# A change to a kernel

A Trainium2 kernel in Tile. Each change is traced through the code before it is run; then its result is given, and at the end why.

## The inputs

From the reference program:

~~~python
D_MODEL = 1024
BATCH = 1
SEQ = 256
DEPTH = 2
N_HEADS = 16
HEAD_DIM = D_MODEL // N_HEADS
D_FF = 4 * D_MODEL
N_MIXERS = 2
N_A_LAYERS = (DEPTH + 1) // 2
N_B_LAYERS = DEPTH // 2
NUM_BUCKETS = 32
MAX_DISTANCE = 128
MOBA_BLOCK = 256
MOBA_TOPK = 3
MOBA_Q_CHUNK = 64
DSA_Q_LORA = 256
DSA_KV_LORA = 256
IDX_HEADS = 8
IDX_DIM = 64
DSA_TOPK_MAX = 256
DSA_Q_CHUNK = 128
DSA_IN_DIM = DSA_Q_LORA + DSA_KV_LORA + IDX_DIM + IDX_HEADS
EPS = 1e-6
NEG = -1e30
CHUNK = 64
Q_BLOCK = 128
NORM_EPS = 1e-6
NEG_INF = -1e30
N_EVEN = (DEPTH + 1) // 2
N_ODD = DEPTH // 2
RWKV_HEAD_DIM = 64
RWKV_WIDTH = D_MODEL // 2
RWKV_HEADS = RWKV_WIDTH // RWKV_HEAD_DIM
DECAY_LORA = 64
ICLR_LORA = 64
GATE_LORA = 160
RWKV_GN_EPS = 1e-5 * RWKV_HEAD_DIM
RWKV_SPLITS = (RWKV_WIDTH, 2 * RWKV_WIDTH, 3 * RWKV_WIDTH,
               3 * RWKV_WIDTH + DECAY_LORA, 3 * RWKV_WIDTH + DECAY_LORA + ICLR_LORA)
RWKV_COLS = 3 * RWKV_WIDTH + DECAY_LORA + ICLR_LORA + GATE_LORA
S5_GROUP = 16
def setup_inputs(seed=0):
    out = dict(first_inputs(seed))
    for name, value in second_inputs(seed + 1).items():
        if name != "x":
            out[name + "_2"] = value
    return out
def setup_inputs(seed=0):
    import zlib
    import numpy as np
    out = dict(_drawn_inputs(seed))
    spreads = {}
    factors = {'norm_xattn_2': 8.0,
     'norm_mem_2': 7.368,
     'xa_q_gain_2': 8.0,
     'xa_k_gain_2': 8.0,
     'rw_k_k_2': 2.722,
     'rw_ln_w_2': 5.502,
     'rw_ln_b_2': 3.686,
     's5_lam_re_2': 200.0,
     's5_b_glu_2': 8.0,
     'da_q_gain_2': 4.968,
     'da_k_gain_2': 5.774,
     'da_lam_q1_2': 8.0,
     'da_lam_q2_2': 2.897,
     'da_lam_k2_2': 3.914,
     'da_sub_gain_2': 3.243,
     'moe_b_router_2': 86.545}
    for name, (base, spread) in spreads.items():
        noise = np.random.default_rng([zlib.crc32(name.encode()), seed]).standard_normal(out[name].shape)
        drawn = base * np.exp(spread * noise) if base else spread * noise
        out[name] = jnp.asarray(drawn.astype(out[name].dtype))
    for name, factor in factors.items():
        out[name] = (out[name] * factor).astype(out[name].dtype)
    return out
~~~

## The kernel

This version passes the check below. Parts that the changes do not touch are left out, as marked.

~~~python
import math
from contextlib import ExitStack
import numpy as np
import concourse.bass as bass
import concourse.tile as tile
from concourse import mybir
F32 = mybir.dt.float32
F32R = mybir.dt.float32r
BF16 = mybir.dt.bfloat16
I32 = mybir.dt.int32
U8 = mybir.dt.uint8
AF = mybir.ActivationFunctionType
OP = mybir.AluOpType
AX = mybir.AxisListType
PSUM = bass.MemoryType.PSUM
# ... lines 16 to 22 stand in the diff
    k, n = w.shape
    return np.ascontiguousarray(w.reshape(k // (128 * kt), kt, 128, n).transpose(0, 2, 1, 3)).reshape(k // (128 * kt), 128, kt * n)
def colv(v):
    return np.ascontiguousarray(np.asarray(v).reshape(-1, 128).T)
# ... lines 27 to 34 left out
def constants():
# ... lines 36 to 46 left out
    mt = np.zeros((7, 128, 128), np.float32)
    for n in range(7):
        b = 1 << n
        mt[n] = (i // (2 * b) == j // (2 * b)) & (i // b % 2 == 1) & (j // b % 2 == 0)
# ... lines 51 to 56 left out
    e8 = np.arange(8)
# ... lines 58 to 72 left out
def host(inp):
# ... lines 74 to 76 left out
    cols = []
# ... lines 78 to 95 left out
    at, parts, where = 0, [], {}
    for n, v in cols:
        p = colv(v)
        where[n] = (at, p.shape[1])
        at += p.shape[1]
        parts.append(p)
    a["cols"] = np.ascontiguousarray(np.concatenate(parts, 1))
    a["rel_bias"] = g["rel_bias"]
    wq = g["moba_w_qkv"][0]
    a["moba_qk"] = t_a(wq[:, :2048])
    a["moba_v"] = t_d(wq[:, 2048:])
# ... lines 107 to 116 stand in the diff
    a["mem"] = g["mem_2"].reshape(2, 128, 1024)
    for i in range(2):
# ... lines 119 to 125 stand in the diff
        w = g[f"moe_w_{n}_2"][0]
        a["moe_" + n] = np.ascontiguousarray(w.reshape(8, 2, 4, 128, 7, 512).transpose(0, 4, 1, 3, 2, 5)).reshape(112, 128, 2048)
    w = g["moe_w_down_2"][0]
# ... lines 129 to 135 stand in the diff
    a["s5_c"] = np.stack([dup(g[f"s5_c_{n}_2"][0].transpose(2, 0, 1)) for n in ("re", "im")], 1)
# ... lines 137 to 143 stand in the diff
    a["ff_g"], a["ff_u"] = t_a(g["ff_w_gate_2"][0]), t_a(g["ff_w_up_2"][0])
    a["ff_d"] = t_d(g["ff_w_down_2"][0])
    w = g["da_w_qkv_2"][0]
    for i, n in enumerate("qkv"):
        a["da_" + n] = t_d(w[:, i * 1024:(i + 1) * 1024])
    a["da_o"] = t_d(g["da_w_o_2"][0])
    a["da_lam"] = np.stack([g[f"da_lam_{n}_2"][0] for n in ("q1", "q2", "k1", "k2")]).reshape(1, 256)
    for i in range(2):
        a[f"mlp_up{i}"] = t_a(g["mlp_w_up"][i])
        a[f"mlp_dn{i}"] = t_d(g["mlp_w_down"][i])
    return a, where
class Net:
    def __init__(self, tc, a, where, es):
        self.tc, self.nc, self.a, self.where = tc, tc.nc, a, where
        p = lambda name, bufs, **k: es.enter_context(tc.tile_pool(name=name, bufs=bufs, **k))
        self.con = p("con", 1)
        self.wp = p("wp", 3)
        self.xp = p("xp", 2)
        self.xt_es = es.enter_context(ExitStack())
        self.sm = p("sm", 3)
        self.ps = p("ps", 4, space=PSUM)
        self.dr = p("dr", 1, space=DRAM)
        self.xtp = self.xt_es.enter_context(tc.tile_pool(name="xt", bufs=2))
        nc = self.nc
        self.ident = self.con.tile([128, 128], F32, name="ident")
        nc.sync.dma_start(self.ident, a["c_ident"])
        nc_cols = a["cols"].shape[1]
        self.cols = self.con.tile([128, nc_cols], F32, name="cols")
        nc.scalar.dma_start(self.cols, a["cols"])
        self.mhalf = self.con.tile([128, 16], F32, name="mhalf")
        nc.vector.memset(self.mhalf, -0.5)
    def col(self, name, i=0, n=1):
        o, _ = self.where[name]
        return self.cols[:, o + i:o + i + n]
    def phase(self, name):
        self.ph = self.tc.tile_pool(name=name, bufs=2)
        return self.ph
    def w(self, src, n=2048):
# ... lines 182 to 192 stand in the diff
        return self.ps.tile([128, 512], F32, name="pt")
    def mm3(self, out, l, r, first, last):
        mm = self.nc.tensor.matmul
        mm(out, l[0], r[0], start=first, stop=False)
        mm(out, l[0], r[1], start=False, stop=False)
        mm(out, l[1], r[0], start=False, stop=last)
    def rstd(self, ss, n, eps, width=2):
        nc = self.nc
        v = self.sm.tile([128, width], F32, name="rstd_v")
# ... lines 202 to 205 left out
    def split(self, ps, hi, lo, scale=None):
        nc = self.nc
        if scale is None:
            nc.scalar.copy(hi, ps)
            nc.vector.tensor_tensor(lo, ps, hi.bitcast(F32), op=OP.subtract)
        else:
            nc.scalar.activation(hi, ps, AF.Copy, scale=scale)
            nc.vector.scalar_tensor_tensor(lo, ps, scale, hi.bitcast(F32), op0=OP.mult, op1=OP.subtract)
    def rms(self, xs, eps=1e-6):
# ... lines 215 to 223 left out
    def norm_t(self, xs, gname, perm=False):
        xn = self.rms(xs)
        hi = self.xtp.tile([128, 8, 256], F32R, name="xhi")
        lo = self.xtp.tile([128, 8, 256], F32R, name="xlo")
        for k2 in range(4):
            p = self.pt()
            for j in range(2):
                k = 2 * k2 + j
                for t in range(2):
# ... lines 233 to 235 left out
                    self.nc.tensor.transpose(o, xn[t][:, k * 128:(k + 1) * 128], self.ident)
            for j in range(2):
                k = 2 * k2 + j
                self.split(p[:, j * 256:j * 256 + 256], hi[:, k], lo[:, k], self.col(gname, k))
        return hi, lo
# ... lines 241 to 251 stand in the diff
    def step_d(self, acc, xt, src, kbase, first, last, kt=2):
        w = self.w(src)
        for k in range(kt):
            for t in range(2):
# ... lines 256 to 262 stand in the diff
        for u in range(n):
            self.step_d(acc, xt, src[u], 2 * u, u == 0, u == n - 1)
        return acc
# ... lines 266 to 292 left out
    def heads16(self, qt, kt, v, mask=None):
# ... lines 294 to 296 left out
        for hp in range(8):
            po = self.pt()
            for hh in range(2):
# ... lines 300 to 304 left out
                L = self.ph.tile([128, 384], F32, name="L")
# ... lines 306 to 309 left out
                P, _ = self.softmax(L, [(0, 128), (128, 256)])
# ... lines 311 to 320 left out
    def softmax(self, L, groups, scaled=True):
# ... lines 322 to 325 left out
        P = self.ph.tile([128, L.shape[1]], F32, name="P")
# ... lines 327 to 336 left out
    def moba(self, xs):
        nc, a = self.nc, self.a
        xt = self.norm_t(xs, "ln_attn0")
        acc = self.proj_d(xt, a["moba_v"])
# ... lines 341 to 348 left out
        at = lambda z: (lambda h: z[(h % 2) * 64:(h % 2) * 64 + 64, h // 2])
        o = self.heads16(at(q), at(k), v)
        return self.residual(xs, self.proj_d(o, a["moba_o"]))
    def dsa(self, xs):
        nc, a, ph = self.nc, self.a, self.ph
        xt = self.norm_t(xs, "ln_attn1")
        acc = [self.acc() for _ in range(2)]
        for u in range(2):
# ... lines 357 to 363 stand in the diff
        for t in range(2):
            o = pi[:, t * 72:t * 72 + 72]
            for k in range(8):
                for j, q in enumerate(xt):
# ... lines 368 to 382 left out
        for j, g in enumerate(("dsa_g_q", "dsa_g_kv")):
            hi = ph.tile([128, 2, 256], F32R, name=f"chi{j}", bufs=1)
            lo = ph.tile([128, 2, 256], F32R, name=f"clo{j}", bufs=1)
# ... lines 386 to 395 left out
        k2 = ph.tile([128, 2, 128], F32, name="k2", bufs=1)
# ... lines 397 to 437 left out
        self.small_a(self.w(a["dsa_uk"]), ckv, 1024, lambda m, p, n: nc.vector.tensor_copy(k[:, m:m + n], p))
        acc = self.open_d()
        self.step_d(acc, ckv, a["dsa_uv"], 0, True, True)
        v = self.token_major(acc)
        at = lambda z: (lambda h: z[(h % 2) * 64:(h % 2) * 64 + 64, h // 2])
        o = self.heads16(at(q), at(k), v, mask)
        return self.residual(xs, self.proj_d(o, a["dsa_o"]))
    def small_a(self, w, xt, n, put):
        for m in range(0, n // 128, 2):
# ... lines 447 to 454 stand in the diff
        for t in range(2):
            y = self.ph.tile([128, 1024], F32, name=f"{name}{t}", bufs=1)
            for c in range(2):
                self.nc.vector.tensor_copy(y[:, c * 512:c * 512 + 512], acc[t][c])
            v.append(y)
        return v
    def mlp(self, xs, i):
# ... lines 462 to 478 stand in the diff
        for t in range(2):
            y = self.xp.tile([128, 1024], F32, name="x", bufs=3)
            self.nc.sync.dma_start(y, self.a["x"][t])
            xs.append(y)
# ... lines 483 to 495 left out
        self.nc.vector.tensor_scalar(t, self.col(name, 0, n), by, None, op0=OP.mult)
# ... lines 497 to 511 left out
    def xattn_kv(self, l):
        nc, a, ph = self.nc, self.a, self.ph
# ... lines 514 to 518 left out
        mt = self.norm_t(ms, f"norm_mem{l}")
# ... lines 520 to 522 left out
    def normed_t(self, acc, gain, name):
        nc, ph = self.nc, self.ph
        y = [ph.tile([128, 1024], F32, name="hn") for _ in range(2)]
        self.head_norm(acc, 256, y)
        hi = ph.tile([128, 8, 256], F32R, name=name + "hi", bufs=1)
        lo = ph.tile([128, 8, 256], F32R, name=name + "lo", bufs=1)
# ... lines 529 to 539 left out
    def xattn(self, xs, l, kv):
        nc, a, ph = self.nc, self.a, self.ph
        xt = self.norm_t(xs, f"norm_xattn{l}")
# ... lines 543 to 546 left out
        for h in range(4):
# ... lines 548 to 551 left out
            P, _ = self.softmax(ps, [(0, 256), (256, 256)])
# ... lines 553 to 563 left out
            self.split(po, f(ohi), f(olo))
        return self.residual(xs, self.proj_d((ohi, olo), a[f"xa_o{l}"]))
    def swiglu(self, xs):
        nc, a, ph = self.nc, self.a, self.ph
# ... lines 568 to 576 stand in the diff
            nc.vector.tensor_tensor(z, s, pu, op=OP.mult)
            hi = ph.tile([128, 2, 256], F32R, name="hhi")
# ... lines 579 to 584 stand in the diff
        l_init = 0.8 - 0.6 * math.exp(-0.3 * 1)
        lv = ph.tile([128, 4, 64], F32, name="lv", bufs=1)
# ... lines 587 to 589 left out
        ls = sm.tile([128, 2], F32, name="ls")
        nc.vector.tensor_reduce(ls, lp, axis=AX.X, op=OP.add)
        le = sm.tile([128, 2], F32, name="le")
# ... lines 593 to 598 left out
        xt = self.norm_t(xs, "norm_mix1")
# ... lines 600 to 614 left out
        for h in range(8):
            Ps = []
            for c in range(2):
# ... lines 618 to 621 left out
                L = ph.tile([128, 384], F32, name="L")
# ... lines 623 to 645 left out
        hi = self.xtp.tile([128, 8, 256], F32R, name="xhi")
        lo = self.xtp.tile([128, 8, 256], F32R, name="xlo")
# ... lines 648 to 655 left out
    def rwkv_in(self, xt, out, tmp):
        nc, a = self.nc, self.a
        names = ["r", "r", "k", "k", "v", "v", "l", "g2"]
        for u in range(8):
            mt = 2 if u < 7 else 1
            if u < 7:
                p = self.proj_a(xt, a["rw_in"][u])
                n = 128
            else:
                w = self.w(a["rw_gd"], 256)
# ... lines 666 to 672 stand in the diff
                nc.scalar.copy(z[0:n, m, 1:257].rearrange("p (c q h) -> p c q h", h=2, q=4), p[0:n, m * 256:m * 256 + 256].rearrange("p (h q c) -> p c q h", h=2, q=4))
            v = z[0:n, 0:mt, 1:257]
            dz = tmp.tile([128, 2, 256], F32, name="dz")
            nc.vector.tensor_tensor(dz[0:n, 0:mt], z[0:n, 0:mt, 0:256], v, op=OP.subtract)
            o = out[names[u]]
            b = 2 * (u % 2) if u < 6 else 0
            for m in range(mt):
                nc.vector.scalar_tensor_tensor(o[0:n, b + m], dz[0:n, m], self.col("rw_mu", 2 * u + m)[0:n], v[:, m], op0=OP.mult, op1=OP.add)
    def rwkv(self, xt, put):
        nc, a, sm, tc = self.nc, self.a, self.sm, self.tc
        mm, tt, ts, stt = nc.tensor.matmul, nc.vector.tensor_tensor, nc.vector.tensor_scalar, nc.vector.scalar_tensor_tensor
# ... lines 684 to 689 left out
        with tc.tile_pool(name="rwm", bufs=1) as pm:
# ... lines 691 to 700 left out
        with tc.tile_pool(name="rwb", bufs=1) as pb:
            r, v, sig = big("r", pb), big("v", pb), big("sig", pb)
            with tc.tile_pool(name="rwa", bufs=1) as pa:
# ... lines 704 to 708 left out
                with tc.tile_pool(name="rwi", bufs=2) as pi:
# ... lines 710 to 728 left out
            with tc.tile_pool(name="rwc", bufs=1) as pc:
# ... lines 730 to 777 left out
        kt, be = k, av
# ... lines 779 to 784 left out
        with tc.tile_pool(name="rwd", bufs=1) as ph:
            self.rwkv_core(ph, AR, kt, be, vt, ktt, btt, fac, mk, lv, lvt, blk, bonus, gv, put)
    def loaded(self, pool, shape, name, src, dt=F32):
        t = pool.tile(shape, dt, name=name, bufs=1)
        self.nc.sync.dma_start(t, src)
        return t
    def rwkv_core(self, ph, AR, kt, be, vt, ktt, btt, fac, mk, lv, lvt, blk, bonus, gv, put):
        nc = self.nc
        mm, tt, ts, stt = nc.tensor.matmul, nc.vector.tensor_tensor, nc.vector.tensor_scalar, nc.vector.scalar_tensor_tensor
# ... lines 794 to 892 left out
        tt, ts, stt = nc.vector.tensor_tensor, nc.vector.tensor_scalar, nc.vector.scalar_tensor_tensor
# ... lines 894 to 905 left out
        ts(q, q, 1.0, None, op0=OP.add)
        e = t("e", I32)
        ts(e, k, 127.0, 8388608.0, op0=OP.add, op1=OP.mult)
        tt(out, q, e.bitcast(F32), op=OP.mult)
# ... lines 910 to 912 left out
        ts, stt = nc.vector.tensor_scalar, nc.vector.scalar_tensor_tensor
# ... lines 914 to 931 left out
        tt = (eng or self.nc.vector).tensor_tensor
# ... lines 933 to 935 left out
        tt(t1, x[0], y[0], op=OP.mult)
        tt(t2, x[1], y[1], op=OP.mult)
        tt(t3, x[0], y[1], op=OP.mult)
        tt(t4, x[1], y[0], op=OP.mult)
        tt(o[0], t1, t2, op=OP.subtract)
        tt(o[1], t3, t4, op=OP.add)
    def s5_pre(self):
        nc, a, tc = self.nc, self.a, self.tc
        tt, ts, stt = nc.vector.tensor_tensor, nc.vector.tensor_scalar, nc.vector.scalar_tensor_tensor
# ... lines 945 to 948 left out
        with tc.tile_pool(name="s5p", bufs=1) as p:
# ... lines 950 to 1027 left out
            with tc.tile_pool(name="s5q", bufs=2) as pq:
# ... lines 1029 to 1062 left out
    def s5(self, xt, put):
        nc, a, tc, ph = self.nc, self.a, self.tc, self.ph
        tt, ts, stt, mm = nc.vector.tensor_tensor, nc.vector.tensor_scalar, nc.vector.scalar_tensor_tensor, nc.tensor.matmul
        fl = lambda z: z.rearrange("p g n -> p (g n)")
        tab = [self.loaded(ph, [128, 1024], f"tab{i}", self.dR[i]) for i in range(3)]
        co, si, rho = tab
        sw = self.loaded(ph, [128, 128], "sw", a["c_swap"])
        acc = [self.acc() for _ in range(2)]
        for u in range(2):
            w = self.w(a["s5_in"][u])
# ... lines 1073 to 1079 stand in the diff
        U = ph.tile([128, 32, 32], F32, name="U")
        nc.vector.transpose(fl(U), ui.rearrange("p g h j -> p (g h j)"))
        X = ph.tile([128, 1024], F32, name="X")
# ... lines 1083 to 1126 left out
        hi = ph.tile([128, 4, 256], F32R, name="yhi")
        lo = ph.tile([128, 4, 256], F32R, name="ylo")
        order = lambda z: z.rearrange("p (c q h) -> p h q c", h=2, q=4)
        for m in range(4):
            ps = self.pt()
            for h in range(2):
                nc.tensor.transpose(ps[:, h * 128:h * 128 + 128], yt[:, h, 8 * m:8 * m + 8].rearrange("p g j -> p (g j)"), self.ident)
            for h in range(2):
                nc.scalar.copy(order(yf[:, m])[:, h], ps[:, h * 128:h * 128 + 128].rearrange("p (q c) -> p q c", q=4))
            self.split(yf[:, m], hi[:, m], lo[:, m])
        w = self.w(a["s5_glu"])
        for m in range(0, 4, 2):
            ps = self.pt()
# ... lines 1140 to 1147 stand in the diff
    def hybrid(self, xs):
        nc, tc = self.nc, self.tc
        f4 = lambda z: z.rearrange("p a b -> p (a b)")
        xt = self.norm_t(xs, "norm_mix0", True)
        hi = self.xtp.tile([128, 8, 256], F32R, name="xhi")
        lo = self.xtp.tile([128, 8, 256], F32R, name="xlo")
        def put(base):
            def f(g, z):
                o = slice(base + 2 * g, base + 2 * g + 2)
                self.split(f4(z), f4(hi[:, o]), f4(lo[:, o]))
            return f
        with tc.tile_pool(name="rw", bufs=1) as self.ph:
            self.rwkv(xt, put(0))
        with tc.tile_pool(name="s5", bufs=1) as self.ph:
            mark("s5_main")
# ... lines 1163 to 1170 stand in the diff
        br = self.loaded(ph, [128, 8], "br", a["moe_b"].to_broadcast([128, 8]))
# ... lines 1172 to 1180 stand in the diff
            self.split(hn[t], hh[:, t], hl[:, t])
# ... lines 1182 to 1196 stand in the diff
            x = v.unsqueeze(2).to_broadcast([128, n, 8, 8])
            y = v.unsqueeze(3).to_broadcast([128, n, 8, 8])
            g1 = ph.tile([128, n, 8, 8], F32, name=name + "g")
# ... lines 1200 to 1209 left out
        sel, s0, s1 = n8("sel"), n8("s0"), n8("s1")
        ts(sel, rk, 2.0, None, op0=OP.is_lt)
        ts(s0, rk, 0.0, None, op0=OP.is_equal)
        ts(s1, rk, 1.0, None, op0=OP.is_equal)
# ... lines 1214 to 1224 left out
        tt(w, w, wz.unsqueeze(2).to_broadcast([128, 2, 2]), op=OP.mult)
        gate = n8("gate")
        tt(gate, s0, w[:, :, 0:1].to_broadcast([128, 2, 8]), op=OP.mult)
        tt(tmp, s1, w[:, :, 1:2].to_broadcast([128, 2, 8]), op=OP.mult)
        tt(gate, gate, tmp, op=OP.add)
        pp = self.acc()
        mm(pp[:, 0:8], tri[:, 0], sel[:, 0], start=True, stop=True)
        mm(pp[:, 8:16], tri[:, 1], sel[:, 0], start=True, stop=False)
        mm(pp[:, 8:16], tri[:, 0], sel[:, 1], start=False, stop=True)
        mm(pp[:, 16:24], tri[:, 1], sel[:, 0], start=True, stop=False)
        mm(pp[:, 16:24], tri[:, 1], sel[:, 1], start=False, stop=True)
        pos, cnt = n8("pos"), n8("cnt", 1)
        nc.vector.tensor_copy(pos, pp[:, 0:16].rearrange("p (t e) -> p t e", t=2))
        nc.vector.tensor_copy(cnt, pp[:, 16:24].unsqueeze(1))
        er = ranks(cnt, 1, "er")
# ... lines 1240 to 1257 stand in the diff
                sh = sm.tile([128, 1], F32, name="sh")
                ts(sh, posr[:, t, r:r + 1], -float(base), None, op0=OP.add)
# ... lines 1260 to 1268 stand in the diff
                at = 0
# ... lines 1270 to 1276 stand in the diff
                    for j in range(2):
                        for t in range(2):
                            mm(p[:, j * 256:j * 256 + 256], src[:, t, (2 * k2 + j) * 128:(2 * k2 + j + 1) * 128], OH[:, t], start=t == 0, stop=t == 1)
                    cp(dst[:, 2 * k2:2 * k2 + 2], p.rearrange("p (j c) -> p j c", j=2))
            OT = ph.tile([128, 2, 256], F32R, name="OT", bufs=3)
            p = self.pt()
            for s in range(2):
                for t in range(2):
                    nc.tensor.transpose(p[:, s * 256 + t * 128:s * 256 + t * 128 + 128], OH[:, t, s * 128:s * 128 + 128].bitcast(F32), self.ident)
            nc.vector.tensor_copy(OT, p.rearrange("p (s t) -> p s t", s=2))
            return xg, OT
        def scatter(y, OT, s, r):
            yh = ph.tile([128, 2, 512], F32R, name="yh")
            yl = ph.tile([128, 2, 512], F32R, name="yl")
            for c in range(2):
                self.split(y[c], yh[:, c], yl[:, c])
            for t in range(2):
                for c in range(2):
                    p = self.pt()
# ... lines 1296 to 1306 stand in the diff
            tt(z, s, pu, op=OP.mult)
# ... lines 1308 to 1391 stand in the diff
        MARK(name)
def program(tc, a, where, out):
    with ExitStack() as es:
        n = Net(tc, a, where, es)
        pool = lambda name, bufs=2: tc.tile_pool(name=name, bufs=bufs)
        xs = n.load_x()
        with pool("bias") as n.ph:
            mark("t5_bias")
# ... lines 1400 to 1418 left out
        xs = n.hybrid(xs)
# ... lines 1420 to 1447 left out
~~~

## The check

Each version is built for the chip and then run in the instruction-level simulator with its race detector on. The run must end, and the outputs must be finite and agree with the reference within bounds. A version can fail by a data race, a semaphore race, a deadlock, NaN or inf, wrong values, a read of memory that it has not written, or a refusal by the build. The simulator fills memory that was never written with NaN and refuses most reads of bytes that still belong to an earlier tile. Tile gives a tile its slot at its first write; tiles of one tag take their slots in the order in which the code first writes them, while other ready work may be reordered; a deadlock over slots is found when the kernel is built.

## Change 1, to the kernel above

~~~diff
--- before.py
+++ after.py
@@ -16,7 +16,10 @@
 DRAM = bass.MemoryType.DRAM
 NEG = -1e30
 D, S, H = 1024, 256, 16
-def t_a(w, cols=256):
+def t_a(w, mt=2):
+    k, n = w.shape
+    return np.ascontiguousarray(w.reshape(k // 128, 128, n // (128 * mt), mt, 128).transpose(2, 1, 3, 0, 4)).reshape(n // (128 * mt), 128, -1)
+def t_k(w, cols):
     k, n = w.shape
     return np.ascontiguousarray(w.reshape(k // 128, 128, n // cols, cols).transpose(2, 1, 0, 3)).reshape(n // cols, 128, -1)
 def t_d(w, kt=2):
@@ -107,10 +110,10 @@
     a["moba_o"] = t_d(g["moba_w_o"][0])
     w = g["dsa_w_in"][0]
     a["dsa_in"] = t_d(w[:, :512], 4)
-    a["dsa_ix"] = t_a(w[:, 512:], 72)[0]
-    a["dsa_uq"] = t_d(g["dsa_w_uq"][0])[0]
-    a["dsa_qi"] = t_d(g["dsa_w_qi"][0])[0]
-    a["dsa_uk"] = t_d(np.ascontiguousarray(g["dsa_w_uk"][0].transpose(2, 0, 1)).reshape(256, 1024))[0]
+    a["dsa_ix"] = t_k(w[:, 512:], 72)[0]
+    a["dsa_uq"] = t_a(g["dsa_w_uq"][0], 8)[0]
+    a["dsa_qi"] = t_a(g["dsa_w_qi"][0], 4)[0]
+    a["dsa_uk"] = t_a(np.ascontiguousarray(g["dsa_w_uk"][0].transpose(2, 0, 1)).reshape(256, 1024), 8)[0]
     a["dsa_uv"] = t_d(np.ascontiguousarray(g["dsa_w_uv"][0].transpose(1, 0, 2)).reshape(256, 1024))[0]
     a["dsa_o"] = t_d(g["dsa_w_o"][0])
     a["gfin"] = g["final_norm"].reshape(1, 1024)
@@ -119,7 +122,7 @@
         w = g["xa_w_kv_2"][i]
         a[f"xa_k{i}"], a[f"xa_v{i}"] = t_d(w[:, :1024]), t_d(w[:, 1024:])
         a[f"xa_q{i}"], a[f"xa_o{i}"] = t_d(g["xa_w_q_2"][i]), t_d(g["xa_w_o_2"][i])
-    a["moe_r"] = t_a(g["moe_w_router_2"][0], 8)[0]
+    a["moe_r"] = t_k(g["moe_w_router_2"][0], 8)[0]
     a["moe_b"] = g["moe_b_router_2"]
     a["gffn"] = g["norm_ffn_2"][1:2]
     for n in ("gate", "up"):
@@ -129,7 +132,7 @@
     a["moe_down"] = np.ascontiguousarray(w.reshape(8, 14, 2, 128, 1024).transpose(0, 1, 3, 2, 4)).reshape(112, 128, 2048)
     w = g["hy_w_in_2"][0]
     a["rw_in"] = t_a(w[:, :1792])
-    a["rw_gd"] = t_a(w[:, 1792:1824], 32)[0]
+    a["rw_gd"] = t_k(w[:, 1792:1824], 32)[0]
     a["s5_in"] = t_d(w[:, 1824:], 4)
     dup = lambda v: np.concatenate([v, v], 0)
     a["s5_b"] = np.stack([dup(g[f"s5_b_{n}_2"][0].transpose(1, 0, 2)) for n in ("re", "im")], 1)
@@ -137,7 +140,7 @@
     a["s5_lam"] = np.stack([dup(g[f"s5_lam_{n}_2"][0].T) for n in ("re", "im")], 1)
     a["s5_dt"] = g["s5_log_dt_2"]
     a["s5_d"] = np.tile(g["s5_d_2"][0].reshape(32, 16).T, (8, 1))
-    a["s5_glu"] = t_d(g["s5_w_glu_2"][0], 4)[0]
+    a["s5_glu"] = t_a(g["s5_w_glu_2"][0], 4)[0]
     a["rw_wa"] = np.concatenate([g["rw_w_up_2"][0], g["rw_a_up_2"][0]], 0)
     a["rw_g1"], a["rw_g2"] = np.ascontiguousarray(g["rw_g_up_2"][0][:128]), np.ascontiguousarray(g["rw_g_up_2"][0][128:])
     a["hy_o"] = t_d(g["hy_w_out_2"][0])
@@ -182,11 +185,16 @@
         nc = self.nc
         raw = self.wp.tile([128, 2048], F32, name="raw", bufs=4)
         nc.sync.dma_start(raw[:, :n], src)
-        hi = self.wp.tile([128, 2048], F32R, name="hi")
-        nc.scalar.copy(hi[:, :n], raw[:, :n])
-        lo = self.wp.tile([128, 2048], F32R, name="lo")
-        nc.vector.tensor_tensor(lo[:, :n], raw[:, :n], hi[:, :n].bitcast(F32), op=OP.subtract)
-        return hi, lo
+        his, los = [], []
+        for o in range(0, n, 1024):
+            c = min(1024, n - o)
+            hi = self.wp.tile([128, 1024], F32R, name="hi", bufs=6)
+            nc.scalar.copy(hi[:, :c], raw[:, o:o + c])
+            lo = self.wp.tile([128, 1024], F32R, name="lo", bufs=6)
+            nc.vector.tensor_tensor(lo[:, :c], raw[:, o:o + c], hi[:, :c].bitcast(F32), op=OP.subtract)
+            his.append(hi)
+            los.append(lo)
+        return lambda o, c: [z[o // 1024][:, o % 1024:o % 1024 + c] for z in (his, los)]
     def acc(self):
         return self.ps.tile([128, 512], F32, name="acc")
     def pt(self):
@@ -241,11 +249,9 @@
     def proj_a(self, xt, src, kt=8, mt=2):
         w = self.w(src, kt * mt * 128)
         p = self.pt()
-        cols = mt * 128
         for m in range(mt):
             for k in range(kt):
-                o = k * cols + m * 128
-                self.mm3(p[:, m * 256:(m + 1) * 256], [q[:, o:o + 128] for q in w], [q[:, k] for q in xt], k == 0, k == kt - 1)
+                self.mm3(p[:, m * 256:(m + 1) * 256], w((m * kt + k) * 128, 128), [q[:, k] for q in xt], k == 0, k == kt - 1)
         return p
     def open_d(self):
         return [[self.acc() for _ in range(2)] for _ in range(2)]
@@ -256,7 +262,7 @@
                 l = [q[:, kbase + k, t * 128:(t + 1) * 128] for q in xt]
                 for c in range(2):
                     o = k * 1024 + c * 512
-                    self.mm3(acc[t][c], l, [q[:, o:o + 512] for q in w], first and k == 0, last and k == kt - 1)
+                    self.mm3(acc[t][c], l, w(o, 512), first and k == 0, last and k == kt - 1)
     def proj_d(self, xt, src):
         n = src.shape[0]
         acc = self.open_d()
@@ -357,7 +363,7 @@
             w = self.w(a["dsa_in"][u])
             for k in range(4):
                 for t in range(2):
-                    self.mm3(acc[t], [q[:, 4 * u + k, t * 128:(t + 1) * 128] for q in xt], [q[:, k * 512:k * 512 + 512] for q in w], u + k == 0, u * 4 + k == 7)
+                    self.mm3(acc[t], [q[:, 4 * u + k, t * 128:(t + 1) * 128] for q in xt], w(k * 512, 512), u + k == 0, u * 4 + k == 7)
         wx = ph.tile([128, 8, 72], F32, name="wx", bufs=1)
         nc.sync.dma_start(wx, a["dsa_ix"].rearrange("p (k c) -> p k c", k=8))
         pi = self.pt()
@@ -447,8 +453,7 @@
             p = self.pt()
             for j in range(2):
                 for k in range(2):
-                    o = k * n + (m + j) * 128
-                    self.mm3(p[:, j * 256:(j + 1) * 256], [z[:, o:o + 128] for z in w], [z[:, k] for z in xt], k == 0, k == 1)
+                    self.mm3(p[:, j * 256:(j + 1) * 256], w(((m + j) * 2 + k) * 128, 128), [z[:, k] for z in xt], k == 0, k == 1)
             put(m, p.rearrange("p (m t) -> p m t", m=2), 2)
     def token_major(self, acc, name="v"):
         v = []
@@ -462,17 +467,21 @@
         nc, a = self.nc, self.a
         xt = self.norm_t(xs, f"ln_mlp{i}")
         acc = self.open_d()
-        for u in range(16):
-            p = self.proj_a(xt, a[f"mlp_up{i}"][u])
+        f = lambda z: z.rearrange("p a b -> p (a b)")
+        def down(u, p):
             r = self.ph.tile([128, 512], F32, name="r")
             nc.scalar.activation(r, p, AF.Relu)
             s = self.ph.tile([128, 512], F32, name="s")
             nc.vector.tensor_tensor(s, r, r, op=OP.mult)
             hi = self.ph.tile([128, 2, 256], F32R, name="hhi")
             lo = self.ph.tile([128, 2, 256], F32R, name="hlo")
-            f = lambda z: z.rearrange("p a b -> p (a b)")
             self.split(s, f(hi), f(lo))
             self.step_d(acc, (hi, lo), a[f"mlp_dn{i}"][u], 0, u == 0, u == 15)
+        p = self.proj_a(xt, a[f"mlp_up{i}"][0])
+        for u in range(16):
+            q = self.proj_a(xt, a[f"mlp_up{i}"][u + 1]) if u < 15 else None
+            down(u, p)
+            p = q
         return self.residual(xs, acc)
     def load_x(self):
         xs = []
@@ -568,9 +577,7 @@
         xt = self.norm_t(xs, "norm_ffn0")
         acc = self.open_d()
         f = lambda z: z.rearrange("p a b -> p (a b)")
-        for u in range(11):
-            pg = self.proj_a(xt, a["ff_g"][u])
-            pu = self.proj_a(xt, a["ff_u"][u])
+        def down(u, pg, pu):
             s = ph.tile([128, 512], F32, name="s")
             nc.scalar.activation(s, pg, AF.Silu)
             z = ph.tile([128, 512], F32, name="r")
@@ -579,6 +586,12 @@
             lo = ph.tile([128, 2, 256], F32R, name="hlo")
             self.split(z, f(hi), f(lo))
             self.step_d(acc, (hi, lo), a["ff_d"][u], 0, u == 0, u == 10)
+        g = self.proj_a(xt, a["ff_g"][0])
+        for u in range(11):
+            q = self.proj_a(xt, a["ff_u"][u])
+            h = self.proj_a(xt, a["ff_g"][u + 1]) if u < 10 else None
+            down(u, g, q)
+            g = h
         return self.residual(xs, acc)
     def diff(self, xs):
         nc, a, ph, sm = self.nc, self.a, self.ph, self.sm
@@ -666,7 +679,7 @@
                 p = self.pt()
                 n = 32
                 for k in range(8):
-                    self.mm3(p[0:32, 0:256], [z[:, k * 32:k * 32 + 32] for z in w], [z[:, k] for z in xt], k == 0, k == 7)
+                    self.mm3(p[0:32, 0:256], w(k * 32, 32), [z[:, k] for z in xt], k == 0, k == 7)
             z = tmp.tile([128, 2, 257], F32, name="zs")
             nc.vector.memset(z[0:n, 0:mt, 0:1], 0.0)
             for m in range(mt):
@@ -1073,7 +1086,7 @@
             for k in range(4):
                 for h in range(2):
                     l = [q[:, 4 * u + k, h * 128:h * 128 + 128] for q in xt]
-                    self.mm3(acc[h], l, [q[:, k * 512:k * 512 + 512] for q in w], u + k == 0, u * 4 + k == 7)
+                    self.mm3(acc[h], l, w(k * 512, 512), u + k == 0, u * 4 + k == 7)
         ui = ph.tile([128, 32, 2, 16], F32, name="ui")
         for h in range(2):
             nc.scalar.copy(ui[:, :, h], acc[h].rearrange("p (g j) -> p g j", j=16))
@@ -1140,8 +1153,7 @@
             o = ph.tile([128, 2, 256], F32, name="o")
             for j in range(2):
                 for k in range(4):
-                    c = k * 512 + (m + j) * 128
-                    self.mm3(ps[:, j * 256:j * 256 + 256], [z[:, c:c + 128] for z in w], [hi[:, k], lo[:, k]], k == 0, k == 3)
+                    self.mm3(ps[:, j * 256:j * 256 + 256], w(((m + j) * 4 + k) * 128, 128), [hi[:, k], lo[:, k]], k == 0, k == 3)
                 nc.scalar.activation(o[:, j], ps[:, j * 256:j * 256 + 256], AF.Sigmoid, bias=self.col("s5_b_glu", m + j))
             tt(o, o, yf[:, m:m + 2], op=OP.mult)
             put(m // 2, o)
@@ -1163,8 +1175,8 @@
             self.s5(xt, put(4))
         mark("hy_out")
         return self.residual(xs, self.proj_d((hi, lo), self.a["hy_o"]))
-    def moe(self, xs, out):
-        nc, a, tc, ph, sm = self.nc, self.a, self.tc, self.ph, self.sm
+    def route(self, xs, ph, hh, hl, selr, posr, gater, ints):
+        nc, a, tc, sm = self.nc, self.a, self.tc, self.sm
         tt, ts, stt, mm = nc.vector.tensor_tensor, nc.vector.tensor_scalar, nc.vector.scalar_tensor_tensor, nc.tensor.matmul
         gb = self.loaded(ph, [128, 1024], "gb", a["gffn"].to_broadcast([128, 1024]))
         wr = self.loaded(ph, [128, 8, 8], "wr", a["moe_r"].rearrange("p (k e) -> p k e", k=8))
@@ -1172,9 +1184,6 @@
         tri = self.loaded(ph, [128, 2, 128], "tri", a["c_tri"].rearrange("p (a b) -> p a b", a=2))
         ltri = self.loaded(ph, [128, 8, 8], "ltri", a["c_ltri"].rearrange("p (a b) -> p a b", a=8))
         e8 = self.loaded(ph, [128, 8], "e8", a["c_e8"])
-        iota = self.loaded(ph, [128, 256], "iota", a["c_iota"])
-        hh = ph.tile([128, 2, 1024], F32R, name="hh")
-        hl = ph.tile([128, 2, 1024], F32R, name="hl")
         hn = self.rms(xs)
         for t in range(2):
             tt(hn[t], hn[t], gb, op=OP.mult)
@@ -1182,15 +1191,16 @@
         lg = ph.tile([128, 2, 8], F32, name="lg")
         pl = self.acc()
         for t in range(2):
-            ht = ph.tile([128, 8, 128], F32, name="ht")
             for k2 in range(2):
+                ht = ph.tile([128, 4, 128], F32, name="ht")
                 p = self.pt()
                 for j in range(4):
                     k = 4 * k2 + j
                     nc.tensor.transpose(p[:, j * 128:j * 128 + 128], hn[t][:, k * 128:k * 128 + 128], self.ident)
-                nc.scalar.copy(ht[:, 4 * k2:4 * k2 + 4], p.rearrange("p (j c) -> p j c", j=4))
-            for k in range(8):
-                mm(pl[:, t * 8:t * 8 + 8], ht[:, k], wr[:, k], start=k == 0, stop=k == 7)
+                nc.scalar.copy(ht, p.rearrange("p (j c) -> p j c", j=4))
+                for j in range(4):
+                    k = 4 * k2 + j
+                    mm(pl[:, t * 8:t * 8 + 8], ht[:, j], wr[:, k], start=k == 0, stop=k == 7)
         tt(lg, pl[:, 0:16].rearrange("p (t e) -> p t e", t=2), br.unsqueeze(1).to_broadcast([128, 2, 8]), op=OP.add)
         n8 = lambda name, n=2: ph.tile([128, n, 8], F32, name=name)
         def ranks(v, n, name):
@@ -1240,18 +1250,30 @@
         oh = n8("oh", 8)
         tt(oh, er.to_broadcast([128, 8, 8]), e8.unsqueeze(2).to_broadcast([128, 8, 8]), op=OP.is_equal)
         pk = ph.tile([128, 8, 8], F32, name="pk")
-        def by_rank(v, name):
+        def by_rank(v, r):
             n = v.shape[1]
-            r = n8(name, n)
             for t in range(n):
                 tt(pk, oh, v[:, t:t + 1].to_broadcast([128, 8, 8]), op=OP.mult)
                 nc.vector.tensor_reduce(r[:, t], pk, axis=AX.X, op=OP.add)
             return r
-        selr, posr, gater = by_rank(sel, "selr"), by_rank(pos, "posr"), by_rank(gate, "gater")
-        cntr, idr = by_rank(cnt, "cntr"), by_rank(e8.unsqueeze(1), "idr")
-        ints = ph.tile([128, 2, 8], I32, name="ints")
+        cntr, idr = n8("cntr", 1), n8("idr", 1)
+        by_rank(e8.unsqueeze(1), idr)
+        by_rank(cnt, cntr)
         nc.vector.tensor_copy(ints[:, 0:1], idr)
         nc.vector.tensor_copy(ints[:, 1:2], cntr)
+        for v, r in ((sel, selr), (pos, posr), (gate, gater)):
+            by_rank(v, r)
+    def moe(self, xs, out):
+        nc, a, tc, ph, sm = self.nc, self.a, self.tc, self.ph, self.sm
+        tt, ts, stt, mm = nc.vector.tensor_tensor, nc.vector.tensor_scalar, nc.vector.scalar_tensor_tensor, nc.tensor.matmul
+        iota = self.loaded(ph, [128, 256], "iota", a["c_iota"])
+        hh = ph.tile([128, 2, 1024], F32R, name="hh")
+        hl = ph.tile([128, 2, 1024], F32R, name="hl")
+        n8k = lambda name, n: ph.tile([128, n, 8], F32, name=name)
+        selr, posr, gater = n8k("selr", 2), n8k("posr", 2), n8k("gater", 2)
+        ints = ph.tile([128, 2, 8], I32, name="ints")
+        with tc.tile_pool(name="moer", bufs=1) as pr:
+            self.route(xs, pr, hh, hl, selr, posr, gater, ints)
         ids = [nc.sync.value_load(ints[0:1, 0, r:r + 1], min_val=0, max_val=7) for r in range(8)]
         def onehot(o, r, t, base, n):
             if base:
@@ -1260,9 +1282,6 @@
             else:
                 sh = posr[:, t, r:r + 1]
             ts(o, iota[:, 0:n], sh, selr[:, t, r:r + 1], op0=OP.is_equal, op1=OP.mult)
-        acc_out = ph.tile([128, 2, 1024], F32, name="acco")
-        for t in range(2):
-            nc.vector.tensor_copy(acc_out[:, t], xs[t])
         def gather(groups):
             OH = ph.tile([128, 2, 256], F32R, name="OH", bufs=2)
             for t in range(2):
@@ -1270,7 +1289,7 @@
                 for r, base, n in groups:
                     onehot(OH[:, t, at:at + n], r, t, base, n)
                     at += n
-            xg = [ph.tile([128, 8, 256], F32R, name="xg" + n, bufs=2) for n in "hl"]
+            xg = [ph.tile([128, 8, 256], F32R, name="xg" + n, bufs=3) for n in "hl"]
             for src, dst, cp in ((hh, xg[0], nc.scalar.copy), (hl, xg[1], nc.vector.tensor_copy)):
                 for k2 in range(4):
                     p = self.pt()
@@ -1296,11 +1315,11 @@
                     l = OT[:, s, t * 128:t * 128 + 128]
                     mm(p, l, yh[:, c], start=True, stop=False)
                     mm(p, l, yl[:, c], start=False, stop=True)
-                    o = acc_out[:, t, c * 512:c * 512 + 512]
+                    o = xs[t][:, c * 512:c * 512 + 512]
                     stt(o, p, gater[:, t, r:r + 1], o, op0=OP.mult, op1=OP.add)
         def unit(name, r, i):
             return self.w(a["moe_" + name][bass.ds(ids[r] * 14 + i, 1)].rearrange("o p c -> (o p) c"))
-        def act(pg, pu, width):
+        def act(pg, pu):
             s = ph.tile([128, 512], F32, name="s", bufs=2)
             nc.scalar.activation(s, pg, AF.Silu)
             z = ph.tile([128, 512], F32, name="z", bufs=2)
@@ -1308,84 +1327,116 @@
             return z
         hparts = lambda: [ph.tile([128, 4, 128], F32R, name="hT" + n, bufs=2) for n in "hl"]
         f3 = lambda z: z.rearrange("p a b -> p (a b)")
-        def narrow(r, xg, s, f, acc):
-            ps = []
-            for n in ("gate", "up"):
+        class Narrow:
+            def __init__(me, r, f, xg, s, acc):
+                me.r, me.f, me.xg, me.s, me.acc = r, f, xg, s, acc
+            def col(me, n):
                 p = self.pt()
+                x = me.xg()
                 for u in range(2):
-                    w = unit(n, r, 2 * f + u)
+                    w = unit(n, me.r, 2 * me.f + u)
                     for k in range(4):
-                        self.mm3(p, [q[:, 4 * u + k, s * 128:s * 128 + 128] for q in xg], [q[:, k * 512:k * 512 + 512] for q in w], u + k == 0, u * 4 + k == 7)
-                ps.append(p)
-            z = act(ps[0], ps[1], 512)
-            p = self.pt()
-            for j in range(4):
-                nc.tensor.transpose(p[:, j * 128:j * 128 + 128], z[:, j * 128:j * 128 + 128], self.ident)
-            hT = hparts()
-            self.split(p, f3(hT[0]), f3(hT[1]))
-            for u in range(2):
-                w = unit("down", r, 2 * f + u)
-                for j in range(2):
+                        self.mm3(p, [q[:, 4 * u + k, me.s * 128:me.s * 128 + 128] for q in x], w(k * 512, 512), u + k == 0, u * 4 + k == 7)
+                return p
+            def gate(me):
+                me.pg = me.col("gate")
+            def up(me):
+                me.pu = me.col("up")
+            def down(me):
+                f = me.f
+                if f == 0:
+                    me.acc[:] = [self.acc() for _ in range(2)]
+                z = act(me.pg, me.pu)
+                p = self.pt()
+                for j in range(4):
+                    nc.tensor.transpose(p[:, j * 128:j * 128 + 128], z[:, j * 128:j * 128 + 128], self.ident)
+                hT = hparts()
+                self.split(p, f3(hT[0]), f3(hT[1]))
+                for u in range(2):
+                    w = unit("down", me.r, 2 * f + u)
+                    for j in range(2):
+                        for c in range(2):
+                            self.mm3(me.acc[c], [q[:, 2 * u + j] for q in hT], w(j * 1024 + c * 512, 512), f + u + j == 0, f == 6 and u + j == 2)
+        class Wide:
+            def __init__(me, f, xg, y):
+                me.f, me.xg, me.y = f, xg, y
+            def col(me, n):
+                ps = [self.pt() for _ in range(2)]
+                for u in range(2):
+                    w = unit(n, 0, 2 * me.f + u)
+                    for k in range(4):
+                        for m in range(4):
+                            x = [q[:, 4 * u + k] for q in me.xg]
+                            o = ps[m // 2][:, (m % 2) * 256:(m % 2) * 256 + 256]
+                            self.mm3(o, w(k * 512 + m * 128, 128), x, u + k == 0 and m % 2 == 0, u + k == 4 and m % 2 == 1)
+                return ps
+            def gate(me):
+                me.pg = me.col("gate")
+            def up(me):
+                me.pu = me.col("up")
+            def down(me):
+                acc = self.open_d()
+                for u in range(2):
+                    z = act(me.pg[u], me.pu[u])
+                    hT = hparts()
+                    self.split(z, f3(hT[0]), f3(hT[1]))
+                    w = unit("down", 0, 2 * me.f + u)
+                    for j in range(2):
+                        for t in range(2):
+                            l = [f3(q)[:, j * 256 + t * 128:j * 256 + t * 128 + 128] for q in hT]
+                            for c in range(2):
+                                self.mm3(acc[t][c], l, w(j * 1024 + c * 512, 512), u + j == 0, u + j == 2)
+                for t in range(2):
                     for c in range(2):
-                        o = j * 1024 + c * 512
-                        self.mm3(acc[c], [q[:, 2 * u + j] for q in hT], [q[:, o:o + 512] for q in w], f + u + j == 0, f == 6 and u + j == 2)
-        def wide(r, xg, f, acc):
-            wg = [unit("gate", r, 2 * f + u) for u in range(2)]
-            wu = [unit("up", r, 2 * f + u) for u in range(2)]
-            for u in range(2):
-                ps = []
-                for w in (wg, wu):
-                    p = self.pt()
-                    for j in range(2):
-                        for k in range(8):
-                            o = (k % 4) * 512 + (2 * u + j) * 128
-                            self.mm3(p[:, j * 256:j * 256 + 256], [q[:, o:o + 128] for q in w[k // 4]], [q[:, k] for q in xg], k == 0, k == 7)
-                    ps.append(p)
-                z = act(ps[0], ps[1], 512)
-                hT = hparts()
-                self.split(z, f3(hT[0]), f3(hT[1]))
-                w = unit("down", r, 2 * f + u)
-                for j in range(2):
-                    for t in range(2):
-                        l = [f3(q)[:, j * 256 + t * 128:j * 256 + t * 128 + 128] for q in hT]
-                        for c in range(2):
-                            o = j * 1024 + c * 512
-                            self.mm3(acc[t][c], l, [q[:, o:o + 512] for q in w], u + j == 0, u + j == 2)
-        mark("experts")
+                        o = me.y[:, t, c * 512:c * 512 + 512]
+                        if me.f == 0:
+                            nc.vector.tensor_copy(o, acc[t][c])
+                        else:
+                            tt(o, o, acc[t][c], op=OP.add)
         x0, OT0 = gather([(0, 0, 256)])
         y0 = ph.tile([128, 2, 1024], F32, name="y0")
-        for f in range(7):
-            acc = self.open_d()
-            wide(0, x0, f, acc)
-            for t in range(2):
-                for c in range(2):
-                    o = y0[:, t, c * 512:c * 512 + 512]
-                    if f == 0:
-                        nc.vector.tensor_copy(o, acc[t][c])
-                    else:
-                        tt(o, o, acc[t][c], op=OP.add)
-        for s in range(2):
-            scatter([y0[:, s, c * 512:c * 512 + 512] for c in range(2)], OT0, s, 0)
-        for grp in ((1, 2), (3, 4), (5, 6), (7, 7)):
-            xg, OT = gather([(r, 0, 128) for r in grp])
-            for s, r in enumerate(grp):
-                if s and r == grp[0]:
-                    continue
-                acc = [self.acc() for _ in range(2)]
-                for f in range(7):
-                    narrow(r, xg, s, f, acc)
-                scatter(acc, OT, s, r)
+        got = {}
+        groups = ((1, 2), (3, 4), (5, 6), (7, 7))
+        def fetch(i):
+            got[i] = gather([(r, 0, 128) for r in groups[i]])
+        fetch(0)
+        items, before, after = [], {}, {}
+        for r in range(1, 8):
+            items.append(Wide(r - 1, x0, y0))
+            acc = []
+            i, s = (r - 1) // 2, (r - 1) % 2
+            if s == 1 or r == 1:
+                before[len(items) + 2] = (lambda i=i: fetch(i + 1)) if r > 1 else None
+            for f in range(7):
+                items.append(Narrow(r, f, (lambda i=i: got[i][0]), s, acc))
+            after[len(items) - 1] = lambda acc=acc, i=i, s=s, r=r: scatter(acc, got[i][1], s, r)
+        last = len(items) - 8
+        after[last] = lambda: [scatter([y0[:, s, c * 512:c * 512 + 512] for c in range(2)], OT0, s, 0) for s in range(2)]
+        for i, it in enumerate(items):
+            if before.get(i):
+                before[i]()
+            it.gate()
+            if i:
+                items[i - 1].down()
+                if i - 1 in after:
+                    after[i - 1]()
+            it.up()
+        items[-1].down()
+        after[len(items) - 1]()
         mark("overflow")
         for r in (1, 2):
             n = nc.values_load(ints[0:1, 1, r:r + 1], min_val=0, max_val=256)
             with tc.If(n > 128):
                 xg, OT = gather([(r, 128, 128), (r, 128, 128)])
-                acc = [self.acc() for _ in range(2)]
+                acc = []
                 for f in range(7):
-                    narrow(r, xg, 0, f, acc)
+                    it = Narrow(r, f, lambda: xg, 0, acc)
+                    it.gate()
+                    it.up()
+                    it.down()
                 scatter(acc, OT, 0, r)
         for t in range(2):
-            nc.sync.dma_start(out[t], acc_out[:, t])
+            nc.sync.dma_start(out[t], xs[t])
 MARK = None
 def mark(name):
     if MARK:
~~~

### Trace

1. Hunks in order.
- `t_a` gets an m-major layout; the old one becomes `t_k`.
- `dsa_ix`, `moe_r`, `rw_gd` move to `t_k`; `dsa_uq`, `dsa_qi`, `dsa_uk`, `s5_glu` move to `t_a`.
- `w` cuts hi/lo into 1024-column tiles with `bufs=6` and returns an accessor.
- `proj_a`, `step_d`, `dsa`, `small_a`, `rwkv_in`, `s5` index through it.
- `mlp` and `swiglu` issue the next up/gate projection before the down step.
- `moe` splits off `route` in pool `moer`; `ht` is halved; `by_rank` writes given tiles.
- `acc_out` gives way to `xs`; `xg` goes to `bufs=3`.
- Experts become `Narrow`/`Wide` items, interleaved. PSUM tags `acc` and `pt`, 4 banks each.

2. Does the new `t_a` match its readers? The reshape is (kt,128,unit,mt,128), transposed to (unit, p, m, k, 128), so block (m,k) starts at `(m*kt+k)*128`. `proj_a` with kt=8: m=0 runs 0..1023 in `his[0]`, m=1 runs 1024..2047 in `his[1]`. For `dsa_uk`, 256x1024 with mt=8, kt=2, `small_a` reads `((m+j)*2+k)*128`, last (7*2+1)*128=1920. `s5_glu`, 512x512, kt=4: `((m+j)*4+k)*128`, last 15*128=1920. `dsa_qi` has 4*2*128=1024 columns, as before. All agree.

3. Can an access straddle a 1024 edge? Reads of 512 start at multiples of 512, reads of 128 at multiples of 128, and `rw_gd` reads `w(k*32, 32)` up to 256 with c=256 written. None crosses, and each column read lies in a written prefix. Both hi and lo tiles are F32R, written by a ScalarE copy and a VectorE subtract out of SBUF, so the operands stay legal.

4. `mlp`: p0 is made, then u=0 makes q=p1, down(0,p0). At u=15 q is None and down(15) gets `last`. Two `pt` are live. `swiglu`: g0, q0, h=g1 are three; next trip q1 is the fourth and g2 needs g0's bank, freed by the Silu read in down(0), already earlier in the code. Four `acc` stay open throughout, in the other four banks. No cycle.

5. `Wide.col` puts two open groups in one bank: `start` is `u + k == 0 and m % 2 == 0`. Does m=1 add onto stale data? Issue order at u=0,k=0: m=0 with start on ps[0] columns 0:256, then m=1 without start on 256:512, then m=2 with start on ps[1], then m=3. The Trainium skill's PSUM page says a start clears the written bits over the whole 2 KiB bank in the quadrants written, and names this idiom: start only on the first matmul there, later disjoint-column groups find clear bits and overwrite. All 128 partitions are written, so all quadrants are cleared. At k=1, m=0 has start False and adds; so does m=1. Stop falls on `u + k == 4`, only u=1,k=3, and m odd. TensorE writes land in issue order per that page. Both first matmuls write the same bank of one tile, so Tile keeps them in queue order. The sums are right.

6. `Wide.down` values: pg[u] holds m=2u (columns 0:256) and m=2u+1. After Silu and product, `l` takes `j*256 + t*128`, which is feature block 2u+j, tokens t. The down unit 2f+u holds rows u*256+j*128. That matches `w(j*1024 + c*512, 512)`. f=0 copies to `y0`, f=1..6 add; Wide(r-1) for r=1..7 gives f=0..6 once each.

7. `Narrow`: first at f+u+j==0, last at f==6 and u+j==2, on `me.acc`, filled in place at f==0 by `me.acc[:] =`. The list is shared by seven items and by the `after` lambda. Defaults bind `acc`, `i`, `s`, `r`. The values follow the old code.

8. The `acc` tag has 4 slots. Downs run in item order: Wide0 takes 4 and copies them out; Narrow f=0 of r=1 takes 2; f=6 ends and the scatter reads them in the same trip; only then does Wide1.down take 4. Gates and ups use `pt` only. No overlap holds both.

9. `pt` across trips. Trip i=1: Wide0 holds pg (2) and pu (2); Narrow's gate asks for a fifth, before `items[0].down()`. Its release is the Silu on pg[0], later in the code. Does that Silu depend on the gate? It needs `s` (2 slots), no `pt` and no TensorE work still to come. On ScalarE, before it, stand the gate's weight copies: 2 units, 4 hi tiles. Six slots, and the earlier holders are Wide0's up weights, whose matmuls already have their banks. So the copies finish, the Silu runs, the bank frees. Down u=0 then takes hi tiles five and six; the rest follow as the gate matmuls release. `raw`, 4 slots, is freed by the copies and subtracts alone. Closed.

10. Trip i=8: the Narrow f=6 pair plus Wide1's gate pair are 4. The down's transpose needs one: the Silu and multiply free pg and pu. The scatter then cycles through two banks; its outputs are read by `stt` at once. Wide1.up takes two more. Trip i=9 repeats step 9. The last trip, i=55, then `items[-1].down()`, needs only one bank beyond two.

11. Fetches. `before` is keyed `len(items)+2`, with the Wide already appended, so at f=2. r=2 fetches 1, r=4 fetches 2, r=6 fetches 3; r=1 stores None, skipped by `before.get`. Group 1 is first read at r=3. `xg` slots: x0, g0, g1 fill three. At r=4, g2 needs one: x0 lives until Wide f=6, but g0's last reader was r=2 f=6, and slots come from a free pool. At r=6, g1's is free. `OT`, 3 slots, behaves alike: OT0 lives to `last`, g0's is freed by r=2's scatter. During a fetch two `pt` are held, two remain, each evacuated by copies.

12. `last = len(items) - 8` = 48 of 56, which is Wide(6). Its scatter follows its down, when `y0` holds seven terms. The `after` key 48 is otherwise unused.

13. `route`: each ht of 4 blocks is written whole, then read for k=4*k2+j; start at k=0, stop at k=7. With one `ht` buffer, t=0's matmuls precede t=1's, so the t=1 start cannot clear an unfinished group. `selr`, `posr`, `gater`, `ints` are written through `by_rank` and `tensor_copy` before `value_load`. `cntr` and `idr` are [128,1,8], matching `ints[:, 0:1]`. `iota`, now in `moe`, is loaded before `onehot`. What lines 1200 to 1209 and 1214 to 1224 use is not printed.

14. `xs` as accumulator: `rms(xs)` reads it earlier in the code, and each `stt` reads p and o and writes o. Its start value is what `acc_out` copied. The output DMA comes after the overflow blocks. Ordering is tracked by Tile.

15. Space: `xg` grows 16 KiB, `acco` drops 8, `ht` drops 2, and routing tiles (gb 4 KiB and small ones) move to `moer`. hi/lo stay 24 KiB each. The total cannot be formed: the rms tiles and the moe pool opening are left out.

16. Weighing: layouts, flags, slots and lifetimes closed on printed lines. The riskiest access is the unstarted m=1 group in `Wide.col`, closed by the whole-bank clear of `u + k == 0 and m % 2 == 0` issued first. Residual risk is the unseen space total and the five-way `pt` demand. The forecast is a pass.

Verdict before the run: it passes the check (chance of passing: 80 in 100).

### Result

The version passed the check.

## Why change 1 passed

A near version deadlocked:

~~~text
DeadlockException: Deadlock detected!
Tile OH_21315 (needed by I-21316, InstTensorScalarPtr from kernel.py::1274) is waiting for a slot of tag 'OH' (without tag= or offset=, a tile's tag is its name) of pool 'moe' (bufs=2); all of that tag's slots are held by OH_15667, OH_18491.
Tile xgh_15672 (needed by I-15679, InstTensorCopy from kernel.py::1292) is waiting for a slot of tag 'xgh' (without tag= or offset=, a tile's tag is its name) of pool 'moe' (bufs=2); all of that tag's slots are held by xgh_13599, xgh_13662.
[cut]
~~~

From that version to this one (the hunks that bear on the fault; 8 others are left out):

~~~diff
--- before.py
+++ after.py
@@ -1283,5 +1290,5 @@
                     onehot(OH[:, t, at:at + n], r, t, base, n)
                     at += n
-            xg = [ph.tile([128, 8, 256], F32R, name="xg" + n, bufs=2) for n in "hl"]
+            xg = [ph.tile([128, 8, 256], F32R, name="xg" + n, bufs=3) for n in "hl"]
             for src, dst, cp in ((hh, xg[0], nc.scalar.copy), (hl, xg[1], nc.vector.tensor_copy)):
                 for k2 in range(4):
~~~

The tightest place is the lifetime of the gathered inputs. `x0` is read by every `Wide` item, down to the one made with f=6. `before[len(items) + 2]` fetches the next group at r=2, 4 and 6, while the current group still has Narrow items to run (`groups[0]` at r=2). So at r=2 three `xg` pairs live together: `x0`, group 0 and group 1. `name="xg" + n, bufs=3` gives each a slot. At r=4 group 0 is finished, so group 2 reuses its slot.

The near version had `bufs=2`. Its message shows `xgh_15672` waiting while `xgh_13599` and `xgh_13662` hold both slots, likely group 1 against `x0` and group 0. Group 0 is freed only by r=2's remaining Narrow items. Those need `pt` banks behind the gather's own, which wait on the copy into `xgh`, so the wait closes. The `OH` wait, held by `OH_15667` and `OH_18491`, is likely the later groups queued behind it.

The rule comes from the message: a tile waits until a slot of its tag is free. The older kernel also had `bufs=2`, but ran all of `x0` before the groups and fetched each group only after the previous one had been scattered, so two pairs sufficed.

On a chip. No chip run of this version is shown, and a pass in the simulator leaves that open.

The trace in hindsight. Step 11 decided it: "x0, g0, g1 fill three", with g0's last reader at r=2 f=6. Recounted: `x0`, group 0 and group 1 live at r=2's fetch, and group 0 is gone before r=4's. Step 16 named the unstarted m=1 group as the riskiest access, whereas the near run broke on `xg` slots; step 11 had closed that. The pass settles the two doubts left in step 16, the space total, which rested on left-out lines (step 15), and the five-way `pt` demand. It also clears the unprinted lines mentioned in step 13.

To carry over. When a software-pipelined loop prefetches a group before the previous one's last reader, while another tile of the same tag lives through the whole loop, count the tiles of that tag alive at the prefetch and compare the count with `bufs`.
